# A change to a kernel

A Trainium2 kernel in raw Bass. Each change is traced through the code before it is run; then its result is given, and at the end why.

## The inputs

From the reference program:

~~~python
D_MODEL = 1024
BATCH = 1
SEQ = 512
DEPTH = 2
N_EVEN = (DEPTH + 1) // 2
N_ODD = DEPTH // 2
DN_ALPHA = (2 * DEPTH) ** 0.25
DN_BETA = (8 * DEPTH) ** -0.25
LN_EPS = 1e-5
RWKV_WIDTH = D_MODEL // 2
RWKV_HEAD_DIM = 64
RWKV_HEADS = RWKV_WIDTH // RWKV_HEAD_DIM
W_LORA = 64
A_LORA = 64
G_LORA = 128
RWKV_GN_EPS = 64e-5
RWKV_COLS = 3 * RWKV_WIDTH + W_LORA + A_LORA + G_LORA
RWKV_SPLITS = [RWKV_WIDTH, 2 * RWKV_WIDTH, 3 * RWKV_WIDTH, 3 * RWKV_WIDTH + W_LORA, 3 * RWKV_WIDTH + W_LORA + A_LORA]
LRU_WIDTH = D_MODEL // 2
LRU_BLOCKS = 8
LRU_BLOCK = LRU_WIDTH // LRU_BLOCKS
LRU_C = 8.0
LRU_CONV = 4
EVEN_IN = RWKV_COLS + 2 * LRU_WIDTH
EVEN_MIX = RWKV_WIDTH + LRU_WIDTH
CONF_WIDTH = D_MODEL // 2
CONF_CONV = 31
SSM_INNER = D_MODEL
SSM_HEAD_DIM = 64
SSM_HEADS = SSM_INNER // SSM_HEAD_DIM
SSM_GROUPS = 2
SSM_HEADS_PER_GROUP = SSM_HEADS // SSM_GROUPS
SSM_STATE = 128
SSM_CONV = 4
SSM_CHUNK = 128
SSM_XBC = SSM_INNER + 2 * SSM_GROUPS * SSM_STATE
N_MEM = 256
~~~

The reference program's inputs, by name, type and shape:

~~~text
x: float32 [1, 512, 1024]
mem: float32 [1, 256, 1024]
ev_w_in: float32 [1, 1024, 2816]
ev_mu: float32 [1, 1792]
ev_w0: float32 [1, 512]
ev_w2: float32 [1, 64, 512]
ev_a0: float32 [1, 512]
ev_a2: float32 [1, 64, 512]
ev_g2: float32 [1, 128, 512]
ev_k_k: float32 [1, 512]
ev_k_a: float32 [1, 512]
ev_r_k: float32 [1, 8, 64]
ev_gn_g: float32 [1, 512]
ev_gn_b: float32 [1, 512]
ev_lru_conv_w: float32 [1, 4, 512]
ev_lru_conv_b: float32 [1, 512]
ev_lru_wa: float32 [1, 8, 64, 64]
ev_lru_ba: float32 [1, 512]
ev_lru_wx: float32 [1, 8, 64, 64]
ev_lru_bx: float32 [1, 512]
ev_lru_lam: float32 [1, 512]
ev_w_out: float32 [1, 1024, 1024]
od_w_in: float32 [1, 1024, 3600]
od_cf_conv_w: float32 [1, 31, 512]
od_cf_conv_b: float32 [1, 512]
od_cf_ln_g: float32 [1, 512]
od_cf_ln_b: float32 [1, 512]
od_ssm_conv_w: float32 [1, 4, 1536]
od_ssm_conv_b: float32 [1, 1536]
od_dt_bias: float32 [1, 16]
od_a_log: float32 [1, 16]
od_d_skip: float32 [1, 16]
od_ssm_norm_g: float32 [1, 1024]
od_w_out: float32 [1, 1536, 1024]
xa_wq: float32 [2, 1024, 1024]
xa_wk: float32 [2, 1024, 1024]
xa_wv: float32 [2, 1024, 1024]
xa_wo: float32 [2, 1024, 1024]
ffn_w1: float32 [2, 1024, 4096]
ffn_w2: float32 [2, 4096, 1024]
ln_mix_g: float32 [2, 1024]
ln_mix_b: float32 [2, 1024]
ln_mem_g: float32 [2, 1024]
ln_mem_b: float32 [2, 1024]
ln_ffn_g: float32 [2, 1024]
ln_ffn_b: float32 [2, 1024]
~~~

## The kernel

This version passes the check below. Parts that the changes do not touch are left out, as marked.

~~~python
from collections import deque
from contextlib import ExitStack
import concourse.bass as bass
from concourse import mybir
F32 = mybir.dt.float32
F32R = mybir.dt.float32r
ALU = mybir.AluOpType
ACT = mybir.ActivationFunctionType
AX_X = mybir.AxisListType.X
P = 128
T = 512
D = 1024
KD = D // P
NT = T // P
MEM = 256
HALF = 512
CHUNK = 1024
W_SLOTS = 3
PAD = 4
PW = PAD + T
ALPHA = 4.0 ** 0.25
# ... lines 22 to 25 left out
QUARTERS = 4
# ... lines 27 to 29 left out
SC = 128
NSC = T // SC
CONF_TAPS = 31
POOL_TAPS = 14
DVE_TAPS = CONF_TAPS - POOL_TAPS - 1
CP = 32
# ... lines 36 to 39 left out
PLACE1 = [(("cgate", "cval")[_i % 2], _i // 2) for _i in range(8)] + [("dtin", 0)] + [("xbc", _i) for _i in range(12)] + \
# ... lines 41 to 48 left out
FIRST = {}
_n = 0
for _name, _count in STREAM:
    FIRST[_name] = _n
# ... lines 53 to 58 stand in the diff
             ("ccw", CONF_TAPS * 4), ("ccb", 4), ("clg", 4), ("clb", 4),
             ("scw", 48), ("scb", 12), ("sng", 8), ("dsk", 8), ("lng", 48), ("lnb", 48), ("dtb", 1), ("alog", 1)]
VEC = {}
_n = 0
for _name, _count in VEC_TILES:
# ... lines 64 to 66 left out
TILES = []
for _l in range(2):
    if _l == 0:
# ... lines 70 to 75 left out
        TILES += [("rgt0", 2), ("rtw0", 2), ("rgt1", 2), ("rtw1", 2), ("rg", 4), ("rat0", 2), ("rrho0", 2), ("rat1", 2),
                  ("rrho1", 2)]
        TILES += [("rst", 4), ("ro", 4)]
# ... lines 79 to 95 stand in the diff
    for _q in range(QUARTERS):
        TILES += [(f"up{_l}_{_q}", 8), (f"down{_l}_{_q}", 8)]
    if _l == 0:
        TILES += [("lnt0_2", 8)]
BANK = {}
AFTER = {}
TILE_OWNER = []
_made = {}
_free = deque(range(8))
_last = [None] * 8
for _name, _count in TILES:
    if _name == "free cacc":
        _free.append(BANK["cacc", _count])
        continue
    for _i in range(_made.get(_name, 0), _made.get(_name, 0) + _count):
        _b = _free.popleft()
        BANK[_name, _i] = _b
        AFTER[_name, _i] = _last[_b]
        _last[_b] = (_name, _i + 1)
        TILE_OWNER.append((_name, _i + 1))
        if _name != "cacc":
            _free.append(_b)
    _made[_name] = _made.get(_name, 0) + _count
TILES = [_tile for _tile in TILES if _tile[0] != "free cacc"]
FAMILY, BEFORE = {}, {}
_seen = {}
for _name, _count in TILES:
    _kind = _name.rstrip("0123456789_")
    FAMILY[_name] = _kind
    BEFORE.setdefault(_name, _seen.get(_kind, 0))
    _seen[_kind] = _seen.get(_kind, 0) + _count
GROUP = {"rdec": "rlora", "ra": "rlora", "rg": "rlora", "rgt": "rt", "rtw": "rt", "rat": "rt", "rrho": "rt",
         "cmean": "c", "csum": "c", "crb": "c"}
for _name in "rss rbon rprod rtok rw lru ryt rz rback stok slast sxt sbt scb sst yoff sbc sy rsum rbc".split():
    GROUP[_name] = _name
RELEASED = {("rst", 1): 3, ("rst", 2): 4, ("rst", 3): 7, ("rst", 4): 7,
            ("ro", 1): 3, ("ro", 2): 4, ("ro", 3): 7, ("ro", 4): 8}
MADE = {_kind: [] for _kind in GROUP.values()}
_n = 0
for _name, _i in TILE_OWNER:
# ... lines 136 to 138 left out
def build(nc, x_tok, x_feat, mem_feat, weights, vectors, lora, lru_w, ln_rows, out):
    with ExitStack() as ctx:
        base = (nc.sbuf_base + 31) // 32 * 32
        place = {"at": base}
        def sb(name, shape, dt=F32, at=None):
            size = 4
            for n in shape[1:]:
                size *= n
            if at is None:
                at = place["at"]
                place["at"] = at + (size + 31) // 32 * 32
            return nc.alloc_sbuf_tensor_at(name, shape, dt, offset=at)
# ... lines 151 to 156 left out
        act_hi = sb("act_hi", [P, 12, T], F32R)
        act_lo = sb("act_lo", [P, 12, T], F32R)
        aux_at = place["at"]
# ... lines 160 to 170 left out
        ident = sb("ident", [P, P])
        ones = sb("ones", [P, P])
# ... lines 173 to 182 left out
        identr = sb("identr", [P, P], F32R, at=eye2_at)
        causal = sb("causal", [P, NSC, SC], at=eye2_at + P * 4)
        causalr = sb("causalr", [P, T], F32R, at=eye2_at + P * 4)
        m_scan = sb("m_scan", [P, T])
        small = sb("small", [P, 256])
        lnst = sb("lnst", [P, NT, 12])
        lnmv = sb("lnmv", [P, NT, 2])
# ... lines 190 to 195 stand in the diff
        lru_at = place["at"]
        lru_sb = sb("lru_sb", [P, 8, P])
        p0 = sb("p0", [P, 22, PW], at=aux_at)
# ... lines 199 to 205 left out
        NBT = [pair("nbt0", h_at, 0), pair("nbt1", h_at, 1)]
# ... lines 207 to 220 left out
        SLOT0 = [2, 3, 0, 1, 4, 5, 6, 7]
# ... lines 222 to 239 left out
        p1 = sb("p1", [P, 29, PW], at=aux_at)
        after_p1 = (aux_at + 29 * PW * 4 + 31) // 32 * 32
        cu = sb("cu", [P, 4, CP + T], at=after_p1)
        cacc = sb("cacc", [P, 4, T], at=after_p1 + 4 * (CP + T) * 4)
        cacc2 = sb("cacc2", [P, 2, T], at=gb_at + 4096)
        sconv = sb("sconv", [P, 2, T], at=after_p1 + 4 * (CP + T) * 4 + 8192)
        cprod = sb("cprod", [P, 2, T], at=lru_at)
        sdt = sb("sdt", [16, 2, T], at=lora_at)
# ... lines 248 to 255 stand in the diff
        xdtd = sb("xdtd", [P, 2, HALF], at=h_at + 12288)
        bt = sb("bt", [P, NSC, 256], at=gb_at)
        cbt = sb("cbt", [P, 2, T], at=gb_at + 4096)
        csq = sb("csq", [P, 4, T], at=after_p1)
        mts = sb("mts", [P, 4, T], at=after_p1)
        spill = nc.dram_tensor("spill", [P, NT, D], F32).ap()
        stm = sb("stm", [P, 4, NSC, 16])
        def mt(n):
            return mts[:, n % 4]
        def xdt(c):
            return xdts[c // 2][:, c % 2]
        def done_of(r, c):
            return small[:, r + 16 * c:r + 16 * c + 16]
        GROWTH, NEGATED, CROOT, RROOT = 0, 64, 202, 206
        assert place["at"] <= nc.sbuf_usable_end and after_p1 + 20992 <= mix_end
        ps = [ctx.enter_context(nc.psum_tensor(f"bank{i}", [P, 512], F32)) for i in range(8)]
        sems = {}
        def S(name):
            if name not in sems:
                sems[name] = ctx.enter_context(nc.semaphore(name))
            return sems[name]
# ... lines 277 to 279 left out
        def bank(stg, i):
            return ps[BANK[stg, i]]
        def of(stg, suffix, n):
            return S(FAMILY[stg] + suffix), BEFORE[stg] + n
        def made(kind, n):
            return S("mixer_mm"), MADE[kind][n - 1]
# ... lines 286 to 336 left out
        def _(pool):
            def fill(t, value):
                pool.memset(t, value).then_inc(S("pool_step"), 1)
                fill.n += 1
                pool.wait_ge(S("pool_step"), fill.n)
# ... lines 342 to 353 left out
            pool.tensor_scalar(center[:], bdones[:], -1.0 / RD, None, ALU.mult).then_inc(S("pool_step"), 1)
            fill.n += 1
            pool.wait_ge(S("pool_step"), fill.n)
            pool.tensor_tensor(center[:], center[:], ident[:], ALU.add).then_inc(S("pool_step"), 1)
# ... lines 358 to 411 left out
            pool.wait_ge(*made("rprod", 10))
            clear(yt_(0, 2), 0)
            pool.wait_ge(*made("rprod", 20))
            clear(yt_(1, 2), 0)
            for j in range(4):
                pool.wait_ge(S("lru_out"), 2 * j + 2)
                pool.tensor_tensor(lc[:, j], lc[:, j], li[:, j], ALU.mult).then_inc(S("l_gx"), 1)
                if j in (1, 2):
                    for b in range(2):
                        pool.wait_ge(*made("rz", 4 * j - 2 + 2 * b))
                        clear(yt_(b, j + 2), 0)
            for b in range(2):
                pool.wait_ge(*made("ryt", 9 + b))
# ... lines 425 to 429 left out
            fill(m_scan[:].rearrange("p (c t) -> p c t", t=SC)[:, :, 0:1], 0.0)
            fill(causal[:], 0.0)
            sel(causal[:], ALU.is_ge, 0, [[0, NSC], [1, SC]], -1, -1e30)
# ... lines 433 to 438 stand in the diff
                    added = (POOL_TAPS - 1) * j + n
                    pool.wait_ge(S("c_prod"), POOL_TAPS * j + n + 1)
                    pool.tensor_tensor(cacc2[:, j % 2], cacc2[:, j % 2], cprod[:, added % 2], ALU.add)\
                        .then_inc(S("c_add"), 1)
                    pool.wait_ge(S("c_add"), added)
            pool.wait_ge(S("h_out"), 16)
            pool.wait_ge(S("s_dtee"), 1)
            for n in range(6):
                c, q = divmod(n, 2)
                pool.wait_ge(S("sxt_out"), n + 1)
                if n >= 2:
                    pool.wait_ge(*made("sst", n - 1))
                cols = slice(q * 512, q * 512 + 512)
                pool.tensor_tensor(xdtd[:, q].rearrange("p (h v) -> p h v", v=64),
                                   xdt(c)[:, cols].rearrange("p (h v) -> p h v", v=64),
                                   bc(stm[:, 2, c, 8 * q:8 * q + 8], 64), ALU.mult).then_inc(S("s_xdtd"), 1)
        @block.tensor
        def _(pe):
            def take(stg, i):
                if AFTER[stg, i]:
                    pe.wait_ge(*out_sem(*AFTER[stg, i]))
                return bank(stg, i)
            def mm3(o, whi, wlo, xhi, xlo, first, last):
# ... lines 462 to 468 stand in the diff
                    s = c % W_SLOTS
                    if k == 0:
                        banks[i] = take(*place[i]) if place else take(stg, i)
                        pe.wait_ge(S("w_split"), c + 1)
                    cols = slice(k * P, k * P + P)
                    last = mm3(banks[i][:, 0:n], w_hi[:, s, cols], w_lo[:, s, cols], xhi[:, k, 0:n], xlo[:, k, 0:n],
                               k == 0, k == KD - 1)
                    if k == KD - 1:
                        last.then_inc(S("chunk_done"), 1)
                first = 0
                if ready:
                    for k in range(KD + 1):
                        if k < KD:
                            pe.wait_ge(*ready(k))
                            piece(0, k)
                        if k:
                            piece(1, k - 1)
                    first = 2
                for i in range(first, count):
                    if i in between:
# ... lines 489 to 494 stand in the diff
                    o = [take(stg, half * tiles + t) for t in range(tiles)]
                    c0 = FIRST[stg] + half * n_half
                    def product(k, t):
                        s, kk = (c0 + k // 2) % W_SLOTS, k % 2
                        cols = slice(kk * HALF, kk * HALF + HALF)
# ... lines 500 to 503 left out
                    for i in range(n_half - together):
                        pe.wait_ge(S("w_split"), c0 + i + 1)
                        for k in (2 * i, 2 * i + 1):
                            if between and half == 0 and k in between:
                                between[k]()
                            if ready and half == 0:
                                pe.wait_ge(*ready(k))
# ... lines 511 to 514 left out
                    for t in range(tiles):
                        for k in range(kts - 2 * together, kts):
                            if ready and half == 0 and t == 0:
                                pe.wait_ge(*ready(k))
# ... lines 519 to 727 left out
            def lru():
                pe.wait_ge(S("l_conv"), 4)
                for j in range(4):
                    for m in range(2):
                        o = take("lru", 2 * j + m)
                        pe.matmul(o[:], lru_sb[:, 4 * m + j], lc[:, j], start=True, stop=True)\
                            .then_inc(S("mixer_mm"), 1)
            def even_mixer():
                def project(n):
                    feature_major(IN0[n][0], IN0[n][1], act_hi, act_lo, T,
                                  ready=(lambda k: (S("x_split"), k // 2 + 1)) if n == 0 else None)
# ... lines 739 to 760 left out
                for b in range(2):
                    pe.wait_ge(*out_sem(f"rz{b}_5", 1))
# ... lines 763 to 765 left out
                    transitions(b, 1)
                scan()
# ... lines 768 to 794 stand in the diff
            def dt_tokens():
                pe.wait_ge(S("s_acum"), 1)
                for m in range(2):
# ... lines 798 to 800 left out
                    last.then_inc(S("mixer_mm"), 1)
            def dt_last():
                o = take("slast", 0)
                pe.wait_ge(*out_sem("stok", 2))
                pe.matmul(o[:, 0:64], lastrow[:], stm[:, 1].rearrange("p c h -> p (c h)"), start=True, stop=True)\
                    .then_inc(S("mixer_mm"), 1)
            def values_to_tokens(c):
                pe.wait_ge(S("s_conv"), 8)
                for q in range(2):
                    o = take("sxt", 2 * c + q)
                    for j in range(4):
                        last = pe.transpose(o[:, j * P:j * P + P],
                                            p1[:, XS + 4 * q + j, PAD + c * SC:PAD + c * SC + SC], ident[:])
                    last.then_inc(S("mixer_mm"), 1)
            def keys_to_tokens():
                pe.wait_ge(S("s_conv"), 12)
                for q in range(2):
# ... lines 818 to 823 left out
                    last.then_inc(S("mixer_mm"), 1)
                for g in range(2):
                    o = take("scb", g)
                    for c in range(NSC):
                        cols = slice(PAD + c * SC, PAD + c * SC + SC)
                        last = pe.matmul(o[:, c * SC:c * SC + SC], p1[:, BS + g, cols], p1[:, CS + g, cols],
                                         start=True, stop=True)
                    last.then_inc(S("mixer_mm"), 1)
            def chunk_states(c):
                pe.wait_ge(*out_sem("sbt", c // 2 + 1))
                for g in range(2):
                    pe.wait_ge(S("s_xdtd"), 2 * c + g + 1)
                    o = take("sst", 2 * c + g)
                    pe.matmul(o[:], bt[:, c, g * P:g * P + P], xdtd[:, g], start=True, stop=True)\
                        .then_inc(S("mixer_mm"), 1)
            def from_states(c):
                for g in range(2):
                    pe.wait_ge(*out_sem("sst", 2 * c - 2 + g + 1))
                    o = take("yoff", 2 * c - 2 + g)
                    pe.matmul(o[:], p1[:, CS + g, PAD + c * SC:PAD + c * SC + SC], prev[:, c - 1, g * HALF:g * HALF + HALF],
                              start=True, stop=True).then_inc(S("mixer_mm"), 1)
            def channel_mean():
                o = take("cmean", 0)
                for j in range(4):
# ... lines 848 to 875 stand in the diff
                        pe.wait_ge(S("s_mt"), hd + 1)
                        for c in range(NSC):
                            rows = slice(64 * q, 64 * q + 64)
                            cols = slice(c * SC, c * SC + SC)
                            pe.matmul(o[rows, cols], xdt(c)[:, hd * 64:hd * 64 + 64], mt(hd)[:, cols],
                                      start=(c == 0), stop=False, skip_group_check=True)
                    pe.wait_ge(S("yoff_out"), 4 + hp // 4 + 1)
                    for c in range(1, NSC):
# ... lines 884 to 891 stand in the diff
                n = 3 * l + which
                for t in range(NT):
# ... lines 894 to 902 left out
            def attention(l):
# ... lines 904 to 912 left out
                for hp in range(2):
                    for t in range(NT):
                        o = take(f"s{l}", 4 * hp + t)
                        tok = slice(t * P, t * P + P)
                        for q in range(2):
                            hd = 2 * hp + q
# ... lines 919 to 946 left out
            def mlp(l):
                for q in range(QUARTERS):
                    feature_major(f"up{l}_{q}", 8, act_hi, act_lo, T,
                                  ready=(lambda k: of(f"lnt{l}_1", "_out", k + 1)) if q == 0 else None)
                    token_major(f"down{l}_{q}", NT, KD, aux_hi, aux_lo,
                                ready=lambda k, q=q: of(f"up{l}_{q}", "_lo", k + 1), by_token=q == QUARTERS - 1)
            for l in range(2):
                if l == 0:
# ... lines 955 to 969 stand in the diff
                if l == 0:
                    to_features(0, 2)
        @block.scalar
        def _(act):
            n_split = [0]
            n_step = [0]
            def step(ins):
                n_step[0] += 1
                ins.then_inc(S("act_step"), 1)
                act.wait_ge(S("act_step"), n_step[0])
            counts = {"in_out": 14}
            def done(ins, name):
                counts[name] = counts.get(name, 0) + 1
                ins.then_inc(S(name), 1)
                act.wait_ge(S(name), counts[name])
            def split(upto):
                while n_split[0] < min(upto, N_CHUNKS):
                    c = n_split[0]
                    s = c % W_SLOTS
                    act.wait_ge(landed[s], 16 * (c // W_SLOTS + 1))
                    if c >= W_SLOTS:
                        act.wait_ge(S("chunk_done"), c - W_SLOTS + 1)
                    act.activation(w_hi[:, s], w_raw[:, s], ACT.Copy).then_inc(S("w_hi_done"), 1)
                    n_split[0] += 1
# ... lines 994 to 1244 left out
            def conf_product(n):
                j, k = divmod(n, POOL_TAPS)
                src = cu[:, j, CP - (CONF_TAPS - 1) + k:CP - (CONF_TAPS - 1) + k + T]
                added = (POOL_TAPS - 1) * j + k
                if k == 0:
                    act.wait_ge(S("cval_out"), j + 1)
                    if j >= 2:
                        act.wait_ge(S("cacc_out"), j - 1)
# ... lines 1253 to 1257 left out
            def conf_first(j):
                act.wait_ge(S("cval_out"), j + 1)
                act.wait_ge(*out_sem(*AFTER["cacc", j]))
                at = CP - (CONF_TAPS - 1) + POOL_TAPS
                done(act.activation(bank("cacc", j)[:], cu[:, j, at:at + T], ACT.Identity, bias=V("ccb", j),
                                    scale=V("ccw", 4 * POOL_TAPS + j)), "c_first")
            def ssd_first(m):
                if m >= 2:
# ... lines 1266 to 1271 stand in the diff
            for i in range(29):
                chunk("in1", i)
                stg, n = PLACE1[i]
                if stg == "cgate":
                    done(act.activation(p1[:, 4 + n, PAD:PW], bank(stg, n)[:], ACT.Sigmoid), "cgate_out")
                elif stg == "dtin":
                    done(act.activation(p1[0:16, DT, PAD:PW], bank(stg, n)[0:16], ACT.Identity,
                                        bias=vec[0:16, VEC["dtb"]:VEC["dtb"] + 1]), "dtin_out")
# ... lines 1280 to 1290 left out
                if i == 8:
                    raw = p1[0:16, DT, PAD:PW]
                    step(act.activation(sdt[:, 0], raw, ACT.Abs))
# ... lines 1294 to 1349 stand in the diff
                    done(act.activation(act_hi[:, i], p1[:, YT1[i], PAD:PW], ACT.Copy), "mix_hi")
            def root(g):
                act.wait_ge(*made("rsum", g + 1))
                at = RROOT + 4 * g
# ... lines 1354 to 1375 stand in the diff
                if i == 7:
                    memory(1)
            attention(1)
            mlp(1)
        @block.vector
        def _(dve):
            n_split = [0]
            n_step = [0]
            def step(ins, lag=0):
                n_step[0] += 1
                ins.then_inc(S("dve_step"), 1)
                if n_step[0] > lag:
                    dve.wait_ge(S("dve_step"), n_step[0] - lag)
            counts = {}
            def done(ins, name):
                counts[name] = counts.get(name, 0) + 1
                ins.then_inc(S(name), 1)
                dve.wait_ge(S(name), counts[name])
            def f(ap):
                return ap.bitcast(F32)
            def split(upto):
                while n_split[0] < min(upto, N_CHUNKS):
                    c = n_split[0]
                    s = c % W_SLOTS
                    dve.wait_ge(S("w_hi_done"), c + 1)
                    dve.tensor_tensor(w_lo[:, s], w_raw[:, s], f(w_hi[:, s]), ALU.subtract).then_inc(S("w_split"), 1)
                    n_split[0] += 1
# ... lines 1403 to 1408 left out
            def tt(o, a, b_, op):
                return dve.tensor_tensor(o, a, b_, op)
            def stt(o, a, s, b_, op0, op1):
                return dve.scalar_tensor_tensor(out=o, in0=a, scalar=s, in1=b_, op0=op0, op1=op1)
            MUL, ADD, SUB = ALU.mult, ALU.add, ALU.subtract
# ... lines 1414 to 1805 left out
            def conf_sum(j):
                dve.wait_ge(S("c_add"), (POOL_TAPS - 1) * (j + 1))
                done(tt(cacc[:, j], bank("cacc", j)[:], cacc2[:, j % 2], ADD), "cacc_out")
            def ssd_conv(m):
                x_, d_ = bank("xbc", m), sconv[:, m % 2]
                dve.wait_ge(S("s_first"), m + 1)
                for k in range(1, 4):
                    ins = stt(d_[:, k:T], x_[:, 0:T - k], V("scw", 12 * (3 - k) + m), d_[:, k:T], MUL, ADD)
                    if k < 3:
                        step(ins)
# ... lines 1816 to 1823 stand in the diff
                for q in range(2):
                    dve.wait_ge(*made("sxt", 2 * c + q + 1))
                    done(tt(by_head(xdt(c)[:, q * HALF:q * HALF + HALF]), by_head(bank("sxt", 2 * c + q)[:]),
                            bc(stm[:, 0, c, 8 * q:8 * q + 8], 64), MUL), "sxt_out")
            def next_state(c):
                for g in range(2):
                    dve.wait_ge(*out_sem("sst", 2 * c - 2 + g + 1))
                    cols = slice(g * HALF, g * HALF + HALF)
                    nxt = by_head(prev[:, c, cols])
                    step(tt(nxt, by_head(prev[:, c - 1, cols]), bc(stm[:, 3, c, 8 * g:8 * g + 8], 64), MUL))
                    dve.wait_ge(*made("sst", 2 * c + g + 1))
                    done(tt(nxt, nxt, by_head(bank("sst", 2 * c + g)[:]), ADD), "sst_out")
            def grown(c):
                dve.wait_ge(S("h_out"), 16)
                for g in range(2):
                    dve.wait_ge(*made("yoff", 2 * c - 2 + g + 1))
# ... lines 1840 to 1843 left out
            for i in range(29):
# ... lines 1845 to 1848 left out
                if 2 <= i < 10 and i % 2 == 0:
                    j = i // 2 - 1
                    dve.wait_ge(S("cgate_out"), j + 1)
                    dve.wait_ge(S("chunk_done"), FIRST["in1"] + i)
                    done(tt(cu[:, j, CP:CP + T], bank("cval", j)[:], p1[:, 4 + j, PAD:PW], MUL), "cval_out")
                if 10 <= i < 22:
# ... lines 1855 to 1904 stand in the diff
                    done(tt(mt(n), mt(n), cbt[:, hp // 4], MUL), "s_mt")
            def rstd(g):
                dve.wait_ge(S("rsum_out"), g + 1)
                root = small[:, RROOT + 4 * g:RROOT + 4 * g + 4]
                done(dve.reciprocal(root, root), "r_rstd")
            def rms(g):
                dve.wait_ge(*made("rbc", g + 1))
                for j in range(4):
                    z_ = p1[:, ZS + 4 * g + j, PAD:PW]
                    done(stt(z_, z_, V("sng", 4 * g + j), bank(f"rbc{g}", 0)[:], MUL, MUL), "mix_f1")
# ... lines 1915 to 1923 stand in the diff
                dve.wait_ge(*made("sy", hp + 1))
                xs, z_ = p1[:, XS + hp, PAD:PW], p1[:, ZS + hp, PAD:PW]
                done(stt(xs, xs, V("dsk", hp), bank(f"sy{hp}", 0)[:], MUL, ADD), "sy_out")
                dve.wait_ge(S("zin_out"), hp + 1)
# ... lines 1928 to 1941 stand in the diff
            for half in range(2):
                for i in range(6):
# ... lines 1944 to 1983 left out
    def tiles(v):
        v = v.reshape(-1, v.shape[-1])
        return v.reshape(v.shape[0] * v.shape[1] // P, P).T
# ... lines 1987 to 1997 left out
    lru = _np.zeros((P, 8, P), _np.float32)
# ... lines 1999 to 2021 left out
~~~

## The check

Each version is built for the chip and then run in the instruction-level simulator with its race detector on. The run must end, and the outputs must be finite and agree with the reference within bounds. A version can fail by a data race, a semaphore race, a deadlock, NaN or inf, wrong values, a read of memory that it has not written, or a refusal by the build. The simulator fills memory that was never written with NaN and refuses most reads of bytes that still belong to an earlier tile.

## Change 1, to the kernel above

~~~diff
--- before.py
+++ after.py
@@ -53,6 +53,9 @@
     _n += _count
 N_CHUNKS = _n
 SOURCE = list(range(N_CHUNKS))
+for _half in range(2):
+    _at = FIRST["out1"] + 6 * _half
+    SOURCE[_at:_at + 6] = [_at + _i for _i in (2, 3, 0, 1, 4, 5)]
 SOURCE[FIRST["in1"]:FIRST["in1"] + 8] = [FIRST["in1"] + _i for _i in (4, 0, 5, 1, 6, 2, 7, 3)]
 VEC_TILES = [("mu", 14), ("w0", 4), ("a0", 4), ("kk", 4), ("ka", 4), ("rk", 4), ("gng", 4), ("gnb", 4),
              ("lcw", 16), ("lcb", 4), ("lba", 4), ("lbx", 4), ("lam", 4),
@@ -79,17 +82,17 @@
         TILES += [("out0", 4), ("rback", 4), ("out0", 4)]
     else:
         INSERTED = {2: [("cacc", 1)], 5: [("cacc", 1)], 8: [("cacc", 1)], 14: [("cacc", 1)],
-                    12: [("free cacc", 0)], 13: [("stok", 2)], 16: [("free cacc", 1)], 18: [("slast", 1)],
+                    12: [("free cacc", 0)], 15: [("stok", 2)], 16: [("free cacc", 1)], 18: [("slast", 1)],
                     20: [("sxt", 2)], 21: [("free cacc", 2), ("sxt", 2)], 22: [("sxt", 2)], 23: [("sxt", 2)],
-                    24: [("sbt", 2), ("scb", 2)], 25: [("free cacc", 3), ("sst", 2), ("cmean", 1)],
-                    26: [("sst", 2), ("yoff", 2)], 27: [("sst", 2), ("csum", 1)], 28: [("yoff", 2), ("crb", 1), ("sbc0", 2)]}
+                    24: [("sbt", 2), ("scb", 2)], 25: [("sst", 2)], 26: [("free cacc", 3), ("sst", 2), ("cmean", 1), ("yoff", 2)],
+                    27: [("sst", 2)], 28: [("yoff", 2)]}
         for _i in range(29):
             TILES += INSERTED.get(_i, []) + [(PLACE1[_i][0], 1)]
-        TILES += [("yoff", 2)]
+        TILES += [("csum", 1), ("yoff", 2), ("sbc0", 2), ("sbc1", 2)]
         for _h in range(8):
-            TILES += [(f"sbc{_h + 1}", 2)] * (_h < 7) + [(f"sy{_h}", 1)]
-            TILES += [("rsum0", 1)] * (_h == 4) + [("rbc0", 1)] * (_h == 6)
-        TILES += [("out1", 4), ("rsum1", 1), ("rbc1", 1), ("out1", 4)]
+            TILES += [(f"sbc{_h + 2}", 2)] * (_h < 6) + [(f"sy{_h}", 1)]
+            TILES += [("crb", 1)] * (_h == 0) + [("rsum0", 1)] * (_h == 1) + [("rsum1", 1)] * (_h == 5) + [("rbc0", 1)] * (_h == 6)
+        TILES += [("out1", 4), ("rbc1", 1), ("out1", 4)]
     TILES += [(f"k{_l}", 8), (f"lnt{_l}_0", 8), (f"v{_l}", 4), (f"q{_l}", 8), (f"s{_l}", 8),
               (f"pt{_l}_0", 4), (f"pt{_l}_1", 4), (f"pv{_l}_0", 4), (f"pv{_l}_1", 4), (f"wo{_l}", 8),
               (f"lnt{_l}_1", 8)]
@@ -190,6 +193,7 @@
         lnsd = sb("lnsd", [P, NT])
         eps = sb("eps", [P, 1])
         omu = sb("omu", [P, 14])
+        heads16 = sb("heads16", [P, 16])
         dend = sb("dend", [P, 2, 2, NRC])
         lora_at = place["at"]
         lora_sb = sb("lora_sb", [P, 2, T])
@@ -248,8 +252,10 @@
         DT, XS, BS, CS, ZS = 8, 9, 17, 19, 21
         YT1 = [0, 1, 2, 3] + [ZS + i for i in range(8)]
         prev = sb("prev", [P, NSC - 1, D], at=aux_at)
-        acum_hi = sb("acum_hi", [16, T], F32R, at=aux_at + 12288)
-        acum_lo = sb("acum_lo", [16, T], F32R, at=aux_at + 14336)
+        from_sums = sb("from_sums", [48, T], at=aux_at + 12288)
+        to_sums = sb("to_sums", [48, T], at=aux_at + 14336)
+        head_sums = [sb("head_sums01", [48, 2, T], at=after_p1 + 4 * (CP + T) * 4 + 8192), sb("head_sums23", [48, 2, T], at=lru_at)]
+        SLOT1 = [4, 5, 6, 7, 0, 1, 2, 3, 8, 9, 10, 11]
         assert 16384 <= 8 * PW * 4
         xdts = [sb("xdt01", [P, 2, D], at=act_at + 16384), sb("xdt23", [P, 2, D], at=act_at + 40960)]
         yoff = sb("yoff", [P, NSC - 1, D], at=h_at)
@@ -433,6 +439,11 @@
             pool.tensor_copy(causalr[:], causal[:].rearrange("p c t -> p (c t)")).then_inc(S("pool_step"), 1)
             fill.n += 1
             pool.wait_ge(S("pool_step"), fill.n)
+            pool.tensor_tensor(heads16[:], ident[:, 0:16], ident[:, 32:48], ALU.add).then_inc(S("pool_step"), 1)
+            fill.n += 1
+            pool.wait_ge(S("pool_step"), fill.n)
+            fill(to_sums[:], -1.0)
+            fill(from_sums[:], 1.0)
             pool.tensor_copy(identr[:], ident[:]).then_inc(S("masks"), 1)
             for j in range(4):
                 for n in range(1, POOL_TAPS):
@@ -462,7 +473,7 @@
                 pe.matmul(o, whi, xlo, start=first, stop=False)
                 pe.matmul(o, wlo, xhi, start=False, stop=False)
                 return pe.matmul(o, whi, xhi, start=False, stop=last)
-            def feature_major(stg, count, xhi, xlo, n, ready=None, between={}, place=None):
+            def feature_major(stg, count, xhi, xlo, n, ready=None, between={}, inside={}, place=None):
                 banks = {}
                 def piece(i, k):
                     c = FIRST[stg] + i
@@ -489,6 +500,8 @@
                         between[i]()
                     for k in range(KD):
                         piece(i, k)
+                        if i in inside:
+                            inside[i](k)
             def token_major(stg, tiles, kts, xhi, xlo, ready=None, between=None, by_token=False, slot=range(12)):
                 n_half = kts // 2
                 for half in range(2):
@@ -768,27 +781,34 @@
             def decay_rows(hp):
                 for q in range(2):
                     hd = 2 * hp + q
+                    pe.wait_ge(S("s_head"), hd + 1)
                     o = take(f"sbc{hp}", q)
-                    head = identr[0:16, hd:hd + 1].to_broadcast([16, P])
-                    pe.matmul(o[:], head, acum_hi[:], start=True, stop=False)
-                    pe.matmul(o[:], head, acum_lo[:], start=False, stop=False)
-                    pe.matmul(o[:], identr[:], causalr[:], start=False, stop=True).then_inc(S("mixer_mm"), 1)
-            def token_sums(name, tiles):
-                o = take(name, 0)
+                    to_head = head_sums[hp % 2]
+                    for c in range(NSC):
+                        cols = slice(c * SC, c * SC + SC)
+                        pe.matmul(o[:, cols], from_sums[:, cols], to_head[:, q, cols], start=(c == 0), stop=False,
+                                  skip_group_check=True)
+                    pe.matmul(o[:], identr[:], causalr[:], start=False, stop=True, skip_group_check=True)\
+                        .then_inc(S("mixer_mm"), 1)
+            def token_sums(o, tile, j):
                 for c in range(NSC):
-                    for j in range(4):
-                        last = pe.matmul(o[:, c:c + 1], tiles(j)[:, c * SC:c * SC + SC], ones[:, 0:1], start=(j == 0),
-                                         stop=(j == 3))
-                last.then_inc(S("mixer_mm"), 1)
+                    last = pe.matmul(o[:, c:c + 1], tile[:, c * SC:c * SC + SC], ones[:, 0:1],
+                                     start=(j == 0 and c == 0), stop=(j == 3), skip_group_check=True)
+                return last
+            def square_sums(hp):
+                g, j = divmod(hp, 4)
+                if j == 0:
+                    take(f"rsum{g}", 0)
+                pe.wait_ge(S("s_ysq"), hp + 1)
+                last = token_sums(bank(f"rsum{g}", 0), p1[:, XS + hp, PAD:PW], j)
+                if j == 3:
+                    last.then_inc(S("mixer_mm"), 1)
             def across_features(name, at):
                 o = take(name, 0)
                 for c in range(NSC):
                     last = pe.matmul(o[:, c * SC:c * SC + SC], small[:, at + c:at + c + 1].to_broadcast([P, P]), ident[:],
                                      start=True, stop=True)
                 last.then_inc(S("mixer_mm"), 1)
-            def square_sums(g):
-                pe.wait_ge(S("s_ysq"), 4 * g + 4)
-                token_sums(f"rsum{g}", lambda j: p1[:, XS + 4 * g + j, PAD:PW])
             def square_roots(g):
                 pe.wait_ge(S("r_rstd"), g + 1)
                 across_features(f"rbc{g}", RROOT + 4 * g)
@@ -848,28 +868,26 @@
                     pe.wait_ge(S("cacc_out"), j + 1)
                     last = pe.matmul(o[:], ones[:], cacc[:, j], start=(j == 0), stop=(j == 3))
                 last.then_inc(S("mixer_mm"), 1)
-            def at_25():
-                chunk_states(0)
-                channel_mean()
             def at_26():
                 chunk_states(1)
+                channel_mean()
                 from_states(1)
-            def at_27():
-                chunk_states(2)
-                pe.wait_ge(S("c_sq"), 4)
-                token_sums("csum", lambda j: csq[:, j])
-            def at_28():
-                from_states(2)
-                pe.wait_ge(S("c_rstd"), 1)
-                across_features("crb", CROOT)
-                pe.wait_ge(S("s_alo"), 1)
+            def variance(k):
+                if k % 2:
+                    if k == 1:
+                        take("csum", 0)
+                    pe.wait_ge(S("c_sq"), k // 2 + 1)
+                    last = token_sums(bank("csum", 0), csq[:, k // 2], k // 2)
+                    if k == KD - 1:
+                        last.then_inc(S("mixer_mm"), 1)
+            def odd_mixer():
+                from_states(3)
                 pe.wait_ge(S("masks"), 2)
                 decay_rows(0)
-            def odd_mixer():
-                from_states(3)
+                decay_rows(1)
                 for hp in range(8):
-                    if hp < 7:
-                        decay_rows(hp + 1)
+                    if hp < 6:
+                        decay_rows(hp + 2)
                     o = take(f"sy{hp}", 0)
                     for q in range(2):
                         hd = 2 * hp + q
@@ -884,8 +902,11 @@
                         last = pe.matmul(o[:, c * SC:c * SC + SC], yoff[:, c - 1, hp * P:hp * P + P], ident[:],
                                          start=False, stop=(c == NSC - 1), skip_group_check=True)
                     last.then_inc(S("mixer_mm"), 1)
-                    if hp == 4:
-                        square_sums(0)
+                    if hp == 0:
+                        pe.wait_ge(S("c_rstd"), 1)
+                        across_features("crb", CROOT)
+                    if hp:
+                        square_sums(hp - 1)
                     if hp == 6:
                         square_roots(0)
             def to_features(l, which):
@@ -955,15 +976,16 @@
                     even_mixer()
                 else:
                     feature_major("in1", 29, act_hi, act_lo, T, ready=lambda k: of("lnt0_2", "_out", k + 1),
-                                  between={13: dt_tokens, 18: dt_last, 20: lambda: values_to_tokens(0),
+                                  between={15: dt_tokens, 18: dt_last, 20: lambda: values_to_tokens(0),
                                            21: lambda: values_to_tokens(1), 22: lambda: values_to_tokens(2),
-                                           23: lambda: values_to_tokens(3), 24: keys_to_tokens, 25: at_25, 26: at_26,
-                                           27: at_27, 28: at_28}, place=PLACE1)
+                                           23: lambda: values_to_tokens(3), 24: keys_to_tokens, 25: lambda: chunk_states(0),
+                                           26: at_26, 27: lambda: chunk_states(2), 28: lambda: from_states(2)},
+                                  inside={28: variance}, place=PLACE1)
                     odd_mixer()
                 token_major(f"out{l}", NT, 8 if l == 0 else 12, act_hi, act_lo,
                             ready=lambda k, l=l: (S("mix_lo"), 8 * l + k + 1),
-                            between={2: lambda: square_sums(1), 4: lambda: square_roots(1)} if l else {3: even_back},
-                            slot=range(12) if l else SLOT0)
+                            between={1: lambda: square_sums(7), 5: lambda: square_roots(1)} if l else {3: even_back},
+                            slot=SLOT1 if l else SLOT0)
                 attention(l)
                 to_features(l, 1)
                 mlp(l)
@@ -1266,6 +1288,13 @@
                     act.wait_ge(S("s_conv"), m - 1)
                 done(act.activation(sconv[:, m % 2], bank("xbc", m)[:], ACT.Identity, bias=V("scb", m),
                                     scale=V("scw", 36 + m)), "s_first")
+            def head_row(hp):
+                if hp >= 2:
+                    act.wait_ge(*made("sbc", 2 * hp - 2))
+                for q in range(2):
+                    hd = 2 * hp + q
+                    done(act.activation(head_sums[hp % 2][:, q], to_sums[:], ACT.Copy, scale=heads16[0:48, hd:hd + 1]),
+                         "s_head")
             def ssd_gate(m):
                 act.wait_ge(S("xbc_out"), m + 1)
                 done(act.activation(p1[:, XS + m, PAD:PW], sconv[:, m % 2], ACT.Silu), "s_conv")
@@ -1294,56 +1323,51 @@
                     step(act.activation(sdt[:, 0], sdt[:, 0], ACT.Exp, scale=-1.0))
                     step(act.activation(small[0:16, 200:201], vec[0:16, VEC["alog"]:VEC["alog"] + 1], ACT.Exp))
                     done(act.activation(sdt[:, 0], sdt[:, 0], ACT.Ln, bias=1.0), "s_sp")
-                if i == 11:
+                if i == 12:
+                    act.wait_ge(S("masks"), 2)
                     act.wait_ge(S("s_acum"), 1)
-                    done(act.activation(acum_hi[:], sdt[:, 1], ACT.Copy), "s_ahi")
+                    step(act.activation(to_sums[0:16], sdt[:, 1], ACT.Copy))
+                    done(act.activation(from_sums[32:48], sdt[:, 1], ACT.Copy), "s_sums")
                 if 10 <= i < 22:
                     ssd_gate(i - 10)
                 if i == 17:
                     act.wait_ge(*made("slast", 1))
                     done(act.activation(stm[:, 3], bank("slast", 0)[:, 0:64].rearrange("p (c h) -> p c h", c=NSC),
                                         ACT.Copy), "slast_out")
-                if i == 19:
-                    tokens = stm[:, 1].rearrange("p c h -> p (c h)")
+                if i == 22:
                     act.wait_ge(S("s_dte"), 1)
                     step(act.activation(stm[:, 2], stm[:, 2], ACT.Exp))
                     step(act.activation(stm[:, 3], stm[:, 3], ACT.Exp))
-                    step(act.activation(small[:, GROWTH:GROWTH + 64], tokens, ACT.Exp))
-                    done(act.activation(small[:, NEGATED:NEGATED + 64], tokens, ACT.Copy, scale=-1.0), "s_dtee")
+                    done(act.activation(small[:, GROWTH:GROWTH + 64], stm[:, 1].rearrange("p c h -> p (c h)"), ACT.Exp),
+                         "s_dtee")
                 if i == 23:
                     for q in range(2):
                         act.wait_ge(*made("sbt", q + 1))
                         done(act.activation(bt[:, 2 * q:2 * q + 2].rearrange("p c n -> p (c n)"), bank("sbt", q)[:],
                                             ACT.Copy), "sbt_out")
-                    act.wait_ge(S("cacc_out"), 4)
                     for g in range(2):
+                        if g == 0:
+                            act.wait_ge(S("cacc_out"), 4)
                         act.wait_ge(*made("scb", g + 1))
                         done(act.activation(cbt[:, g], bank("scb", g)[:], ACT.Copy), "scb_out")
                 if i == 24:
                     for g in range(2):
                         act.wait_ge(*made("sst", g + 1))
                         done(act.activation(prev[:, 0, g * HALF:g * HALF + HALF], bank("sst", g)[:], ACT.Copy), "sst_out")
-                if i == 25:
+                if i == 26:
                     for j in range(4):
                         act.wait_ge(S("c_cent"), j + 1)
                         done(act.activation(csq[:, j], cacc[:, j], ACT.Square), "c_sq")
-                if i == 26:
-                    act.wait_ge(*made("c", 2))
-                    done(act.activation(small[:, CROOT:CROOT + 4], bank("csum", 0)[:, 0:4], ACT.Sqrt, bias=eps[:, 0:1],
-                                        scale=1.0 / 512), "csum_out")
+                if i == 27:
+                    head_row(0)
+                    head_row(1)
             split(FIRST["out1"] + W_SLOTS)
             def decays(hp):
                 for n in (2 * hp, 2 * hp + 1):
                     act.wait_ge(*made("sbc", n + 1))
                     if hp >= 2:
                         act.wait_ge(*made("sy", hp - 1))
-                    for c in range(NSC):
-                        cols = slice(c * SC, c * SC + SC)
-                        at = NEGATED + 16 * c + n
-                        ins = act.activation(mt(n)[:, cols], bank(f"sbc{hp}", n % 2)[:, cols], ACT.Exp,
-                                             bias=small[:, at:at + 1])
-                        if c == NSC - 1:
-                            done(ins, "sbc_out")
+                    done(act.activation(mt(n), bank(f"sbc{hp}", n % 2)[:], ACT.Exp), "sbc_out")
             def mix_hi(first, last):
                 for i in range(first, last):
                     act.wait_ge(S("mix_f1"), i - 3)
@@ -1354,22 +1378,30 @@
                 done(act.activation(small[:, at:at + 4], bank(f"rsum{g}", 0)[:, 0:4], ACT.Sqrt, bias=eps[:, 0:1],
                                     scale=1.0 / 512), "rsum_out")
             act.wait_ge(*made("c", 2))
-            decays(0)
-            decays(1)
-            for j in range(4):
+            done(act.activation(small[:, CROOT:CROOT + 4], bank("csum", 0)[:, 0:4], ACT.Sqrt, bias=eps[:, 0:1],
+                                scale=1.0 / 512), "csum_out")
+            for hp in range(2):
+                decays(hp)
+                head_row(hp + 2)
+            def conf_gate(j):
                 act.wait_ge(S("crb_out"), 1)
                 step(act.activation(cacc[:, j], cacc[:, j], ACT.Silu, bias=V("clb", j), scale=V("clg", j)))
-                done(act.activation(act_hi[:, j], cacc[:, j], ACT.Copy), "mix_hi")
+                done(act.activation(act_hi[:, j], cacc[:, j], ACT.Copy), "conf_hi")
             for hp in range(8):
                 if hp < 6:
                     decays(hp + 2)
+                if hp < 4:
+                    head_row(hp + 4)
                 act.wait_ge(S("s_y"), hp + 1)
                 done(act.activation(p1[:, XS + hp, PAD:PW], p1[:, ZS + hp, PAD:PW], ACT.Square), "s_ysq")
                 if hp == 5:
                     root(0)
+                if hp >= 5:
+                    conf_gate(hp - 5)
             mix_hi(4, 8)
             split(FIRST["out1"] + 1 + W_SLOTS)
             root(1)
+            conf_gate(3)
             mix_hi(8, 12)
             for i in range(12):
                 (chunk if i < 11 else ahead)("out1", i)
@@ -1816,8 +1848,8 @@
                     else:
                         done(ins, "xbc_out")
             def taps_by(i):
-                at = [0, 0, 0, 3, 8, 13, 18, 23, 28, 33]
-                return at[i] if i < 10 else min(33 + 2 * (i - 9) if i < 22 else 57 + 5 * (i - 21), 4 * DVE_TAPS)
+                at = [0, 0, 0, 3, 8, 13, 18, 23, 28, 31]
+                return at[i] if i < 10 else min(31 + 2 * (i - 9) if i < 22 else 55 + 4 * (i - 21), 4 * DVE_TAPS)
             def by_head(ap):
                 return ap.rearrange("p (h v) -> p h v", v=64)
             def values(c):
@@ -1855,50 +1887,41 @@
                     ssd_conv(i - 10)
                 if i:
                     conf_taps(taps_by(i - 1), taps_by(i))
-                if i in (10, 14, 19, 23):
-                    conf_sum((10, 14, 19, 23).index(i))
-                if i == 10:
+                if i in (10, 14, 20, 24):
+                    conf_sum((10, 14, 20, 24).index(i))
+                if i == 9:
                     dve.wait_ge(S("s_sp"), 1)
                     dve.wait_ge(S("masks"), 2)
                     raw = p1[0:16, DT, PAD:PW]
                     step(stt(sdt[:, 0], raw, 0.0, sdt[:, 0], ALU.max, ADD))
                     step(dve.tensor_scalar(raw, sdt[:, 0], small[0:16, 200:201], -1.0, MUL, MUL))
                     done(dve.tensor_tensor_scan(sdt[:, 1], m_scan[0:16], raw, 0.0, MUL, ADD), "s_acum")
-                if i == 13:
-                    dve.wait_ge(S("s_ahi"), 1)
-                    done(tt(acum_lo[:], sdt[:, 1], f(acum_hi[:]), SUB), "s_alo")
-                if i == 14:
+                if i == 15:
                     for m in range(2):
                         dve.wait_ge(*made("stok", m + 1))
                         done(dve.tensor_copy(stm[:, m].rearrange("p c h -> p (c h)"), bank("stok", m)[:, 0:64]),
                              "stok_out")
-                if i == 19:
+                if i == 18:
                     dve.wait_ge(S("slast_out"), 1)
                     done(tt(stm[:, 2], stm[:, 3], stm[:, 1], SUB), "s_dte")
                 if 20 <= i < 24:
                     values(i - 20)
-                if i == 25:
+                if i == 26:
                     dve.wait_ge(*made("c", 1))
                     for j in range(4):
                         ins = stt(cacc[:, j], bank("cmean", 0)[:], -1.0 / 512, cacc[:, j], MUL, ADD)
                         done(ins, "c_cent")
                     done(dve.tensor_copy(small[:, 255:256], small[:, 254:255]), "cmean_out")
-                if i == 26:
                     next_state(1)
                     grown(1)
                 if i == 27:
-                    dve.wait_ge(S("csum_out"), 1)
-                    root = small[:, CROOT:CROOT + 4]
-                    done(dve.reciprocal(root, root), "c_rstd")
                     next_state(2)
                 if i == 28:
                     grown(2)
-                    dve.wait_ge(*made("c", 3))
-                    for j in range(4):
-                        step(tt(cacc[:, j], cacc[:, j], bank("crb", 0)[:], MUL))
-                    done(dve.tensor_copy(small[:, 255:256], small[:, 254:255]), "crb_out")
             split(FIRST["out1"] + W_SLOTS)
             grown(3)
+            dve.wait_ge(S("csum_out"), 1)
+            done(dve.reciprocal(small[:, CROOT:CROOT + 4], small[:, CROOT:CROOT + 4]), "c_rstd")
             def scores(hp):
                 for n in (2 * hp, 2 * hp + 1):
                     dve.wait_ge(S("sbc_out"), n + 1)
@@ -1915,9 +1938,17 @@
                 done(dve.tensor_copy(small[:, 255:256], small[:, 254:255]), "rbc_out")
             def mix_lo(first, last):
                 for i in range(first, last):
-                    dve.wait_ge(S("mix_hi"), 8 + i + 1)
-                    src = cacc[:, i] if i < 4 else p1[:, YT1[i], PAD:PW]
-                    done(tt(act_lo[:, i], src, f(act_hi[:, i]), SUB), "mix_lo")
+                    dve.wait_ge(S("mix_hi"), 8 + i - 3)
+                    done(tt(act_lo[:, i], p1[:, YT1[i], PAD:PW], f(act_hi[:, i]), SUB), "mix_lo")
+            def conf_lo(j):
+                dve.wait_ge(S("conf_hi"), j + 1)
+                done(tt(act_lo[:, j], cacc[:, j], f(act_hi[:, j]), SUB), "mix_lo")
+            def conf_norm(first, last):
+                dve.wait_ge(*made("c", 3))
+                for j in range(first, last):
+                    step(tt(cacc[:, j], cacc[:, j], bank("crb", 0)[:], MUL))
+                if last == 4:
+                    done(dve.tensor_copy(small[:, 255:256], small[:, 254:255]), "crb_out")
             scores(0)
             scores(1)
             for hp in range(8):
@@ -1928,14 +1959,18 @@
                 done(tt(z_, xs, z_, MUL), "s_y")
                 if hp < 6:
                     scores(hp + 2)
-                if 1 <= hp < 5:
-                    mix_lo(hp - 1, hp)
-                if hp == 6:
+                if hp in (1, 2):
+                    conf_norm(2 * hp - 2, 2 * hp)
+                if hp == 5:
                     rstd(0)
             rms(0)
             mix_lo(4, 8)
+            conf_lo(0)
+            conf_lo(1)
+            conf_lo(2)
             split(FIRST["out1"] + 1 + W_SLOTS)
             rstd(1)
+            conf_lo(3)
             rms(1)
             mix_lo(8, 12)
             done(dve.tensor_copy(small[:, 255:256], small[:, 254:255]), "mix_done")
~~~

### Trace

1. The diff, in order.
 - `SOURCE` for `out1` is permuted in both halves (2,3,0,1,4,5), to pair with `SLOT1`.
 - `TILES` of layer 1: `stok` moves to 15, `cmean` to 26, `csum` after chunk 28, `sbc` runs two ahead, `crb` after `sy0`, `rsum0` after `sy1`, `rsum1` after `sy5`.
 - SBUF: `heads16`, `from_sums`, `to_sums`, `head_sums`; `acum_hi` and `acum_lo` go.
 - Pool: builds `heads16` and fills `to_sums` and `from_sums` before `masks`.
 - PE: `inside`, new `decay_rows`, per-tile `token_sums` and `square_sums`, `variance`, the `between` map.
 - ACT: `head_row`, sums at i=12, `decays` without bias, `conf_gate`, `conf_hi`.
 - DVE: scan at i=9, `conf_norm`, `conf_lo`, moved steps.

2. Decay algebra. `heads16` column hd is 1 on rows hd and 32+hd. `head_row` leaves row hd of `to_sums` (the sums) and row 32+hd (intended -1). `from_sums` should hold 1 on row hd and the sums on 32..47. The product is acum[t] - acum[s], with s on the output partition, so dropping the `NEGATED` bias is right. `start=(c == 0)` clears the bank's bits once, the other three column blocks overwrite, and the causal matmul adds. The PSUM rule of the Trainium skill allows this.

3. Where do the new buffers lie? `head_sums01` has the address of `sconv`, 4096 bytes each. `ssd_gate(11)` reads `sconv` at ACT i=21, after `xbc_out`, and `head_row(0)` comes at i=27. `head_sums23` lies on `cprod`. ACT waited `S("cacc_out"), 4` at i=23, and `conf_sum` waits all 52 `c_add`. Both closed.

4. `from_sums` covers aux+12288..14336 and `to_sums` aux+14336..16384. `p1` starts at aux with rows of 516*4 = 2064 bytes. Row 5 is 10320..12384, row 6 is 12384..14448, row 7 is 14448..16512. ACT writes those rows: `done(act.activation(p1[:, 4 + n, PAD:PW], bank(stg, n)[:], ACT.Sigmoid), "cgate_out")`, n=1 at i=2, n=2 at i=4, n=3 at i=6, on all 128 partitions. DVE reads them into `cu` at i=4, 6, 8, the last giving `cval_out` 4. The removed `acum_hi` was written at ACT i=11, after `s_acum`, which DVE issued after those reads; that protected the old tenant.

5. Does anything protect `fill(to_sums[:], -1.0)` and `fill(from_sums[:], 1.0)`? They follow the `heads16` add, with only `pool_step` waits, Pool's own semaphore. The printed Pool waits before them are `made("rprod", ...)`, `lru_out`, `made("rz", ...)` and `made("ryt", 9 + b)`, all of layer 0. None is `cgate_out` or `cval_out`. In the other direction Pool signals by `masks`, which ACT meets at `if i == 12:` and DVE at `if i == 9:`, both later than the sigmoids at i=2, 4, 6. So the printed lines put no edge either way between the Pool memsets and ACT's writes to the same bytes. DVE's reads `p1[:, 4 + j, PAD:PW]` are equally exposed. Engines are independent streams that only semaphores order, as the architecture page of the Trainium skill says.

6. Could unseen lines close it? Lines 425 to 429 lie just before the `m_scan` fill and are left out. Only a wait there on `cval_out` 4 or something later would both order the fills and preserve them. An earlier ACT wait on `masks` would order them but let the sigmoid replace the -1 and 1 rows, since nothing rewrites rows 16..47 of `to_sums` or 0..31 of `from_sums`. The diff adds no Pool wait beside the fills. Layer 0's `p0`, also at `aux_at`, has live rows 5 to 7 as well, so an early fill would harm those too.

7. `head_row` handshake. `head_row(2)` waits `made("sbc", 2)`, the two products that read `head_sums01`. PE's `decay_rows(hp + 2)` waits `s_head` 2*hp+6, which ACT's earlier `head_row(hp + 2)` supplies. The rotation is sound.

8. `mixer_mm` counts. `made` returns `MADE[kind][n - 1]`, built in a loop over `TILE_OWNER`, that is in tile order; its body, lines 136 to 138, is left out. `rsum0` stands after `sy1`, but `square_sums` increments only at j==3, on PE's trip hp=4. `rsum1` stands after `sy5`, but its increment comes in `square_sums(7)` inside `out1`. With one count per grouped tile, as the wait scheme implies, waits on `sbc4` to `sy4` are one too high.

9. The middle trips survive: `sbc4`'s second tile is seen once `sy2` lands, `sy2` once `sbc5`'s first lands, and `sy4` once `rsum0` lands. `root(0)`'s wait is met early, but ACT has already waited `s_y` 6, so `rsum0` is complete through DVE.

10. The last trip does not. Let `made("sy", 8)` be N; N includes `rsum1`. When PE finishes `sy7` the count is N-1. DVE waits N before `s_y` 8, ACT waits `s_y` 8 before `s_ysq` 8, and PE waits `s_ysq` 8 in `square_sums(7)` before the missing increment. `square_sums(6)` gives no increment, and `rbc1` comes later. Under that counting rule this is a cycle.

11. The rest. `csum` is taken inside chunk 28 after that chunk's own tile, matching `TILES`. `crb` follows `sy0` in both. `SLOT1` begins 4,5,6,7,0,1,2,3, so weight chunks 2,3,0,1 match `SOURCE`. `mix_lo` is issued for 4..7, then 0..2, then 3, then 8..11, and PE's slots follow that order. `mix_hi` now counts only 4..11, so `8 + i - 3` fits. SBUF growth is 64 bytes for `heads16`; the rest are aliases.

12. At least two faults stand. The unordered Pool fills over rows 5 to 7 of `p1` are met first, at the opening `in1` chunks; the left-out Pool lines are the remaining doubt. The `rsum1` count cycle comes much later and would hang the run if it were reached. The forecast is a data race between Pool's fills and the gate's writes and reads, with a hang the next likeliest outcome.

Verdict before the run: it fails with a data race (chance of passing: 8 in 100).

### Result

The version failed with a data race.

~~~text
RaceCondition: Single-core race (core 0)
WRITE(aux_hi_55) without proper synchronization with prior op WRITE(from_sums_122) which is Pool instruction #100, but this WRITE is only synchronized with Pool instructions through #92.
Prior Instruction I-897 :  PL Memset wait:S[pool_step]>=73 out=[dt.float32@from_sums_122_set:[[512, 48], [1, 512]]] mode=Const constant=1065353216  update:S[pool_step]++1
Current Instruction I-11790 : ACT Activation wait:S[chunk_done]>=53 out=[dt.float32r@aux_hi_55_set+3072:[[4096, 128], [1, 512]]] in=[dt.float32@bank4_set:[[512, 128], [1, 512]], 0, 1, 0] func=ActivationFunctionType.Copy  update:S[q_hi]++1
~~~

## Trying a fix

Step 5 found it: Pool's memset #100 of `from_sums` (1.0) has no edge to ACT, synchronised only through #92. The tenant hit first is layer 0's `aux_hi` row 6 (offset 3072, `q_hi`). `to_sums` shares the slip. Steps 8 to 10's `rsum` counts are mended too.

~~~diff
--- before.py
+++ after.py
@@ -93,4 +93,5 @@
             TILES += [(f"sbc{_h + 2}", 2)] * (_h < 6) + [(f"sy{_h}", 1)]
             TILES += [("crb", 1)] * (_h == 0) + [("rsum0", 1)] * (_h == 1) + [("rsum1", 1)] * (_h == 5) + [("rbc0", 1)] * (_h == 6)
+            TILES += [("free rsum0", 0)] * (_h == 4)
         TILES += [("out1", 4), ("rbc1", 1), ("out1", 4)]
     TILES += [(f"k{_l}", 8), (f"lnt{_l}_0", 8), (f"v{_l}", 4), (f"q{_l}", 8), (f"s{_l}", 8),
@@ -108,6 +109,6 @@
 _last = [None] * 8
 for _name, _count in TILES:
-    if _name == "free cacc":
-        _free.append(BANK["cacc", _count])
+    if _name.startswith("free "):
+        _free.append(BANK[_name[5:], _count])
         continue
     for _i in range(_made.get(_name, 0), _made.get(_name, 0) + _count):
@@ -117,8 +118,8 @@
         _last[_b] = (_name, _i + 1)
         TILE_OWNER.append((_name, _i + 1))
-        if _name != "cacc":
+        if _name not in ("cacc", "rsum0"):
             _free.append(_b)
     _made[_name] = _made.get(_name, 0) + _count
-TILES = [_tile for _tile in TILES if _tile[0] != "free cacc"]
+TILES = [_tile for _tile in TILES if not _tile[0].startswith("free ")]
 FAMILY, BEFORE = {}, {}
 _seen = {}
@@ -443,6 +444,4 @@
             fill.n += 1
             pool.wait_ge(S("pool_step"), fill.n)
-            fill(to_sums[:], -1.0)
-            fill(from_sums[:], 1.0)
             pool.tensor_copy(identr[:], ident[:]).then_inc(S("masks"), 1)
             for j in range(4):
@@ -802,6 +801,8 @@
                 pe.wait_ge(S("s_ysq"), hp + 1)
                 last = token_sums(bank(f"rsum{g}", 0), p1[:, XS + hp, PAD:PW], j)
+                if j == 0:
+                    last.then_inc(S("mixer_mm"), 1)
                 if j == 3:
-                    last.then_inc(S("mixer_mm"), 1)
+                    last.then_inc(S("rsum_made"), 1)
             def across_features(name, at):
                 o = take(name, 0)
@@ -1346,10 +1347,9 @@
                         done(act.activation(bt[:, 2 * q:2 * q + 2].rearrange("p c n -> p (c n)"), bank("sbt", q)[:],
                                             ACT.Copy), "sbt_out")
+                if i == 24:
+                    act.wait_ge(S("cacc_out"), 4)
                     for g in range(2):
-                        if g == 0:
-                            act.wait_ge(S("cacc_out"), 4)
                         act.wait_ge(*made("scb", g + 1))
                         done(act.activation(cbt[:, g], bank("scb", g)[:], ACT.Copy), "scb_out")
-                if i == 24:
                     for g in range(2):
                         act.wait_ge(*made("sst", g + 1))
@@ -1374,5 +1374,5 @@
                     done(act.activation(act_hi[:, i], p1[:, YT1[i], PAD:PW], ACT.Copy), "mix_hi")
             def root(g):
-                act.wait_ge(*made("rsum", g + 1))
+                act.wait_ge(S("rsum_made"), g + 1)
                 at = RROOT + 4 * g
                 done(act.activation(small[:, at:at + 4], bank(f"rsum{g}", 0)[:, 0:4], ACT.Sqrt, bias=eps[:, 0:1],
@@ -1894,4 +1894,6 @@
                     dve.wait_ge(S("masks"), 2)
                     raw = p1[0:16, DT, PAD:PW]
+                    step(dve.memset(to_sums[:], -1.0))
+                    step(dve.memset(from_sums[:], 1.0))
                     step(stt(sdt[:, 0], raw, 0.0, sdt[:, 0], ALU.max, ADD))
                     step(dve.tensor_scalar(raw, sdt[:, 0], small[0:16, 200:201], -1.0, MUL, MUL))
~~~

DVE fills after its `cval_out` 4 reads and before `s_acum`, on which ACT waits. `mixer_mm` now follows tile order and `rsum_made` marks complete sums. `rsum0` keeps its bank past `sbc6`, whose second tile would otherwise wait for `rsum_out` in a cycle. The `scb` copies move to i=24, beside `conf_sum(3)`; the left-out weight splits likely made i=23 a deadlock. Left-out bank or product schedules remain the main risk, yet a pass is likelier than not. Chance of passing: 66 in 100.

The patched version passed the check.

The pass confirms the patched version as a whole; it was not run on a chip. Moving the fills to DVE cures the race. The `rsum` hunks were not tested alone. "likely made i=23 a deadlock" is a guess at left-out lines. "layer 0's `aux_hi`" likewise rests on the left-out chunk list and should read likely.

## Why change 1 failed

The deciding rule is on the architecture page of the Trainium skill: engines synchronise only through semaphores. Before the change ACT wrote `acum_hi` and DVE wrote `acum_lo` on these bytes, both after `s_acum`, so DVE's gate reads and the earlier tenants lay behind them.

The `rsum` tiles break two more rules, neither shown by a run. A count made in tile order holds only if PE increments in that order, and a bank filled over several trips must not come round again to a tile that PE takes before the fill is complete. `rsum1` stays in rotation in the patched version, since no such tile meets its bank.

A chip could give wrong values. A fill that runs early loses its constants to query and gate writes, and a late one spoils live data. Neither order was run on a chip.

The trace in hindsight. The forecast was right. Step 5 decided it: the fills are not ordered with every other user of `aux_at`. The result settles step 6's doubt about left-out lines.

Step 12 names the wrong first victim: "met first, at the opening `in1` chunks". The reported pair is the `aux_hi` write that updates `q_hi`.

Step 9's "The middle trips survive" is likely false (not run; `out_sem` is left out). All eight banks rotate, and the eighth tile after `rsum0` is the second of `sbc6`. At hp=4 its `take` waits for `rsum0`'s release, before `square_sums(3)`, so step 10's `sy7` would not be reached.

Step 8's counting rests on left-out lines. The patched version has neither fault: it holds `rsum0`'s bank back, increments `mixer_mm` at j==0 and marks complete sums with `rsum_made`.

To carry over. When a buffer filled early by a free-running engine is aliased onto reused memory, list every tenant up to the fill's consumer and require the fill to be ordered, directly or through other waits, after the last use of each.
